# A change to a kernel

A Trainium2 kernel in Tile. Each change is traced through the code before it is run; then its result is given, and at the end why.

## The inputs

From the reference program:

~~~python
D_MODEL = 2048
BATCH = 1
SEQ = 256
DEPTH = 2
N_A = DEPTH // 2
N_B = DEPTH - N_A
MIX_W = D_MODEL
MEM_HEADS = 4
MEM_HEAD_DIM = 128
MEM_W = MEM_HEADS * MEM_HEAD_DIM
CHUNK = 128
G_HEADS = 12
G_DIM = 128
G_W = G_HEADS * G_DIM
MLA_HEADS = 12
NOPE_DIM = 128
ROPE_DIM = 64
V_DIM = 128
Q_RANK = 512
KV_RANK = 512
Q_BLOCK = 128
ROPE_THETA = 10000.0
D_FF = 5632
CONV_W = 3
EPS = 1e-6
kernel_name = "yoco_gmlp_mla_memxattn_convffn"
_drawn_inputs = setup_inputs
def setup_inputs(seed: int = 0) -> dict:
    key = jax.random.key(seed)
    ks = jax.random.split(key, 26)
    def nrm(k, shape, scale):
        return jax.random.normal(k, shape, jnp.float32) * scale
    def gain(k, shape):
        return 1.0 + 0.05 * jax.random.normal(k, shape, jnp.float32)
    D = D_MODEL
    return {
        "x": nrm(ks[0], (BATCH, SEQ, D), 1.0),
        "mem": nrm(ks[1], (BATCH, 256, D), 1.0),
        "positions": (jnp.arange(SEQ, dtype=jnp.int32)[None, :]
                      + jax.random.randint(ks[2], (BATCH, 1), 0, 1024, dtype=jnp.int32)),
        "g_mix": gain(ks[3], (DEPTH, D)),
        "g_ffn": gain(ks[4], (DEPTH, D)),
        "g_final": gain(ks[5], (D,)),
        "w_in_a": nrm(ks[6], (N_A, D, 2 * G_W + MEM_W), D ** -0.5),
        "g_v": gain(ks[7], (N_A, G_W)),
        "w_sp": nrm(ks[8], (N_A, G_HEADS, CHUNK, CHUNK), CHUNK ** -0.5),
        "b_sp": 1.0 + 0.1 * jax.random.normal(ks[9], (N_A, G_HEADS, CHUNK), jnp.float32),
        "g_kv": gain(ks[10], (D,)),
        "w_kv_a": nrm(ks[11], (D, KV_RANK + ROPE_DIM), D ** -0.5),
        "g_kv_lat": gain(ks[12], (KV_RANK,)),
        "w_in_b": nrm(ks[13], (N_B, D, Q_RANK + MEM_W), D ** -0.5),
        "g_q_lat": gain(ks[14], (N_B, Q_RANK)),
        "w_uq": nrm(ks[15], (N_B, Q_RANK, MLA_HEADS * (NOPE_DIM + ROPE_DIM)), Q_RANK ** -0.5),
        "w_uk": nrm(ks[16], (N_B, KV_RANK, MLA_HEADS, NOPE_DIM), KV_RANK ** -0.5),
        "w_uv": nrm(ks[17], (N_B, KV_RANK, MLA_HEADS, V_DIM), KV_RANK ** -0.5),
        "g_mem": gain(ks[18], (DEPTH, D)),
        "w_mem_kv": nrm(ks[19], (DEPTH, D, 2 * MEM_W), D ** -0.5),
        "w_out": nrm(ks[20], (DEPTH, MIX_W, D), MIX_W ** -0.5),
        "w_ffn_up": nrm(ks[21], (DEPTH, D, 2 * D_FF), D ** -0.5),
        "conv_w": nrm(ks[22], (DEPTH, CONV_W, 2 * D_FF), CONV_W ** -0.5),
        "conv_b": nrm(ks[23], (DEPTH, 2 * D_FF), 0.01),
        "w_ffn_down": nrm(ks[24], (DEPTH, D_FF, D), D_FF ** -0.5),
    }
def setup_inputs(seed=0):
    import zlib
    import numpy as np
    out = dict(_drawn_inputs(seed))
    spreads = {}
    factors = {'g_v': 3.061,
     'g_kv': 5.241,
     'g_kv_lat': 5.228,
     'g_q_lat': 8.0,
     'g_mem': 8.0,
     'conv_b': 6.249}
    for name, (base, spread) in spreads.items():
        noise = np.random.default_rng([zlib.crc32(name.encode()), seed]).standard_normal(out[name].shape)
        drawn = base * np.exp(spread * noise) if base else spread * noise
        out[name] = __import__('jax').numpy.asarray(drawn.astype(out[name].dtype))
    for name, factor in factors.items():
        out[name] = (out[name] * factor).astype(out[name].dtype)
    return out
~~~

## The kernel

This version passes the check below. Parts that the changes do not touch are left out, as marked.

~~~python
import math
from contextlib import ExitStack, nullcontext
import concourse.bass as bass
import concourse.tile as tile
from concourse import mybir
from concourse.masks import make_identity
F32 = mybir.dt.float32
F32R = mybir.dt.float32r
I32 = mybir.dt.int32
BF16 = mybir.dt.bfloat16
AF = mybir.ActivationFunctionType
ALU = mybir.AluOpType
AX = mybir.AxisListType
P = 128
D = 2048
S = 256
NB = D // P
GH = 12
GW = GH * 128
MH = 4
MW = 512
FF = 5632
FB = FF // P
QR = 512
KR = 512
ROPE = 64
HALF = ROPE // 2
THETA = 10000.0
EPS = 1e-6
FF_GROUPS = (4, 4, 3)
# ... lines 31 to 37 stand in the diff
    for _ in range(count):
        e = math.floor(math.log2(rest)) if rest > 0 else 0
        q = 2.0 ** (e - bits + 1)
        p = math.floor(rest / q) * q
        pieces.append(p)
        rest -= p
        if rest <= 0:
            break
    return pieces
def two_pi_pieces(scale, bits, count):
    from fractions import Fraction
    digits = Fraction(
        "6.283185307179586476925286766559005768394338798750211641949889184615632812572417997256069650684234136"
    ) * Fraction(scale)
    out = []
    rest = digits
    for _ in range(count):
        e = 0
        while Fraction(2) ** (e + 1) <= rest:
            e += 1
        while Fraction(2) ** e > rest:
            e -= 1
        q = Fraction(2) ** (e - bits + 1)
        p = (rest // q) * q
        out.append(float(p))
        rest -= p
    return out
class Kernel:
    def __init__(self, ctx, tc, t, out):
        self.tc, self.nc, self.t, self.out = tc, tc.nc, t, out
        self.ctx = ctx
        self.n = 0
        pool = lambda name, bufs=1, **k: ctx.enter_context(tc.tile_pool(name=name, bufs=bufs, **k))
        self.cp = pool("cp")
        self.wp = pool("wp")
        self.ap = pool("ap")
        self.ps = pool("ps", 8, space=bass.MemoryType.PSUM)
    def uid(self, s):
        self.n += 1
        return f"{s}_{self.n}"
    def psum(self, dt=F32):
        return self.ps.tile([P, 512], dt, tag="ps", name=self.uid("ps"))
    def tmp(self, pool, shape, tag, bufs=2, dt=F32):
        return pool.tile(shape, dt, tag=tag, name=self.uid(tag), bufs=bufs)
    def split_tile(self, tag, moves=False):
        w = self.wp.tile([P, 1088], F32R, tag=tag, name=self.uid(tag), bufs=4 if tag == "whi" else 5)
        return w[:, :1024] if moves else w[:, 19 : 19 + 1024]
    def chunk(self, src, nk, ncol, gains=None, heads=None, moves=False):
        nc, n = self.nc, nk * ncol
        raw = self.wp.tile([P, 1024], F32, tag="raw", name=self.uid("raw"), bufs=4)
        hi, lo = self.split_tile("whi", moves), self.split_tile("wlo", moves)
        view = lambda x: x[:, :n].rearrange("p (k c) -> p k c", k=nk)
        self.last_raw = nc.sync.dma_start(out=view(raw), in_=src).ins.name
        if heads is not None:
            s = view(raw).rearrange("p k (h c) -> p k h c", h=2)
            for c0, c1 in ((0, heads), (heads, ncol // 2)):
                o = lambda x: view(x)[:, :, 2 * c0 : 2 * c1].rearrange("p k (h c) -> p k h c", h=2)
                nc.scalar.activation(o(hi), s[:, :, :, c0:c1], AF.Copy)
                nc.vector.tensor_tensor(o(lo), s[:, :, :, c0:c1], o(hi).bitcast(F32), ALU.subtract)
            return view(hi), view(lo)
        if gains is None:
            nc.scalar.activation(hi[:, :n], raw[:, :n], AF.Copy)
            nc.vector.tensor_tensor(lo[:, :n], raw[:, :n], hi[:, :n].bitcast(F32), ALU.subtract)
        else:
            for k in range(nk):
                s = slice(k * ncol, (k + 1) * ncol)
                nc.scalar.activation(hi[:, s], raw[:, s], AF.Copy, scale=gains[k])
                nc.vector.scalar_tensor_tensor(
                    lo[:, s], raw[:, s], gains[k], hi[:, s].bitcast(F32), ALU.mult, ALU.subtract
                )
        return view(hi), view(lo)
    def stacked(self, src, nk, ncol, gains):
        nc, n = self.nc, nk * ncol
        raw, full = (self.wp.tile([P, 1024], F32, tag="raw", name=self.uid("raw"), bufs=4) for _ in range(2))
        nc.sync.dma_start(out=raw[:, :n].rearrange("p (k c) -> p k c", k=nk), in_=src)
        v3 = lambda x: x[:, :n].rearrange("p (k c) -> p k c", k=nk)
        g3 = gains.rearrange("p (k a) -> p k a", a=1).to_broadcast([P, nk, ncol])
        nc.vector.tensor_tensor(v3(full), v3(raw), g3, ALU.mult)
        blocks = []
        for i, tag in enumerate(("whi", "wlo")):
            w = self.split_tile(tag)
            half = slice(i * nk // 2, (i + 1) * nk // 2)
# ... lines 120 to 122 left out
            blocks += [w[:, j * P : (j + 1) * P] for j in range(nk // 2)]
        return blocks
# ... lines 125 to 134 left out
    def gemm_fm(self, src, kbs, nblk, rhs, evict, nk=2, gain=None, hooks={}):
        accs = [self.psum() for _ in range(nblk)]
        chunks = list(range(0, len(kbs), nk))
        def split(c):
            g = None if gain is None else [gain(kbs[c + i]) for i in range(nk)]
            hi, lo = self.chunk(src(kbs[c], nk), nk, nblk * P, g)
            jobs = []
            for b in range(nblk):
                cols = slice(b * P, (b + 1) * P)
# ... lines 144 to 147 left out
        for n, c in enumerate(chunks):
            self.mm_fm(split(c))
            for f in hooks.get(n, ()):
# ... lines 151 to 159 left out
    def gemm_tm(self, src, nkb, ncol, lhs, evict, nk=2, gain=None, hooks={}, late=0):
        accs = [self.psum() for _ in range(2)]
        nch = nkb // nk
        order = lambda *engines: self.tc.manual_schedule(engines=set(engines)) if late else nullcontext()
        ET = mybir.EngineType
        def half(c, tb, hi, lo, cols=slice(0, ncol)):
# ... lines 166 to 168 left out
        kept = []
        with order(ET.PE):
            for c in range(nch):
                g = None if gain is None else [gain(c * nk + i) for i in range(nk)]
# ... lines 173 to 176 left out
                else:
                    kept.append((c, hi, lo))
                for f in hooks.get(c, ()):
                    f()
            with order(ET.DVE, ET.Activation):
                if late:
                    evict(0, accs[0])
                for c, hi, lo in kept[:-1]:
                    half(c, 1, hi, lo)
                if late:
                    c, hi, lo = kept[-1]
                    half(c, 1, hi, lo, slice(0, ncol // 2))
                    evict(1, accs[1], 0)
                    rest, cols = self.psum(), slice(ncol // 2, ncol)
# ... lines 191 to 209 left out
    def rstd(self, out, sums, n, pool, tag):
# ... lines 211 to 215 left out
        nc.vector.tensor_scalar(v, sums, 1.0 / n, EPS, ALU.mult, ALU.add)
# ... lines 217 to 220 left out
        nc.vector.scalar_tensor_tensor(out, q, 1.5, r, ALU.add, ALU.mult)
# ... lines 222 to 225 left out
    def square_add(self, ssum, x, first, pool):
# ... lines 227 to 229 left out
        else:
            q = self.tmp(pool, [P, S], "sq", 2)
            nc.gpsimd.tensor_tensor(q, x, x, ALU.mult)
            nc.gpsimd.tensor_tensor(ssum, ssum, q, ALU.add)
# ... lines 234 to 260 left out
        raw = self.tmp(self.gp, [P, P], "graw", 2)
# ... lines 262 to 271 left out
        nc, (raw, r) = self.nc, rows
# ... lines 273 to 289 left out
    def rope_angles(self, rt):
# ... lines 291 to 300 left out
        for i, v in enumerate(INV_FREQ):
# ... lines 302 to 307 left out
        for scale, pieces in ((4096.0, two_pi_pieces(4096, 7, 9)), (1.0, two_pi_pieces(1, 10, 5))):
            nc.vector.tensor_scalar(k, ang, 1.0 / (2 * math.pi * scale), magic, ALU.mult, ALU.add)
            nc.vector.tensor_scalar(k, k, magic, None, ALU.subtract)
            for p in pieces:
                nc.vector.scalar_tensor_tensor(ang, k, -p, ang, ALU.mult, ALU.add)
        nc.vector.tensor_scalar(ang, ang, 3.1415925, -3.1415925, ALU.min, ALU.max)
        cos, sin = (self.tmp(rt, [P, S], "u", 2).rearrange("p (a j d) -> p a j d", a=2, j=4) for _ in range(2))
# ... lines 315 to 317 left out
        for j in range(4):
            nc.vector.tensor_scalar(cos[:, :, j, :], k, -2.0, 1.0, ALU.mult, ALU.add)
# ... lines 320 to 322 left out
    def rope_tables(self):
# ... lines 324 to 327 left out
        for i, x in enumerate(self.rope):
# ... lines 329 to 352 left out
    def token_rstd(self, part, pool, rt):
        sums = self.tmp(pool, [P, 2], "sums", 1)
        self.nc.vector.tensor_reduce(sums, part, AX.X, ALU.add)
        self.rstd(rt, sums, D, self.cp, "rt")
# ... lines 357 to 364 left out
    def start(self):
# ... lines 366 to 370 left out
        self.kT = [keep(pool, "kT", i).rearrange("p (h s) -> p h s", h=MH) for i, pool in enumerate((self.mk, self.cp))]
        self.mv = [keep(pool, "mv", i).rearrange("p (a c) -> p a c", a=2) for i, pool in enumerate((self.mk, self.cp))]
# ... lines 373 to 375 left out
        with tc.tile_pool(name="st", bufs=1) as st:
# ... lines 377 to 390 left out
            def xput(k):
                sq = xsum if k == 0 else self.tmp(st, [P, 512], "junk", 2).rearrange("p (k s) -> p k s", k=2)
                keep(nc.scalar.activation(sq, self.x[:, k : k + 2, :], AF.Square))
                if k:
                    keep(nc.vector.tensor_tensor(xsum, xsum, sq, ALU.add))
# ... lines 396 to 398 left out
                if k == NB - 2:
                    nc.vector.tensor_tensor(self.ssum, xsum[:, 0], xsum[:, 1], ALU.add)
# ... lines 401 to 409 left out
            def idle(n):
                acc = self.psum()
                for _ in range(n):
                    nc.tensor.matmul(acc[:, :P], self.ones, self.ones, start=True, stop=True)
            def first_keys(evict):
                src = self.rows(t["w_mem_kv"][0], 0, MW)
                mem = t["mem"][0].rearrange("(a p) c -> p a c", p=P)
                accs = [self.psum() for _ in range(MH)]
                chunks = []
                def tokens(k0, k1):
                    c = slice(k0 * P, k1 * P)
                    nc.sync.dma_start(out=mtok[:, :, c], in_=mem[:, :, c])
                def weights(n=2):
                    raw = self.wp.tile([P, 1024], F32, tag="raw", name=self.uid("raw"), bufs=4)
# ... lines 424 to 427 left out
                def split(k):
                    ch, c, g = chunks[k // 2], slice(k % 2 * MW, (k % 2 + 1) * MW), self.gain("g_mem", k)
# ... lines 430 to 434 left out
                def products(k):
                    _, hi, lo = chunks[k // 2]
                    for n, (w, x) in enumerate(((hi, mhl[:, k, :S]), (lo, mhl[:, k, :S]), (hi, mhl[:, k, S:]))):
                        for b, acc in enumerate(accs):
# ... lines 439 to 471 left out
                for b, acc in enumerate(accs):
# ... lines 473 to 514 left out
    def memory_split(self, l, h, q, keys, rest):
# ... lines 516 to 519 left out
        for tb in range(2):
            c = slice(tb * P, (tb + 1) * P)
# ... lines 522 to 524 left out
    def memory_scores(self, parts, pool):
        nc = self.nc
        acc = self.psum()
        k, q, _ = parts
        for sb in range(2):
            c, o = slice(sb * P, (sb + 1) * P), slice(S + sb * P, S + (sb + 1) * P)
# ... lines 531 to 546 left out
    def memory_turn(self, p, pool, bufs=2):
# ... lines 548 to 556 left out
        nc.vector.tensor_tensor(pT[:, 512:], acc, pT[:, :512].bitcast(F32), ALU.subtract)
        return pT
    def memory_out(self, h, v, pT, hl):
        o = self.psum()
        for mb in range(2):
            c, m = (slice(mb * P, (mb + 1) * P), slice(S + mb * P, S + (mb + 1) * P)), slice(mb * S, (mb + 1) * S)
            self.three(o[:, :S], (v[:, c[0]], v[:, c[1]]), (pT[:, m], pT[:, 512:][:, m]), mb == 0, mb == 1)
        self.split(hl[:, GH + h, :], o[:, :S])
    def add_residual(self, j, acc):
        nc, x = self.nc, self.x
        nc.vector.tensor_tensor(x[:, j, :], acc[:, :S], x[:, j, :], ALU.add)
    def halves(self):
        tiles = [self.ap.tile([P, NB // 2, 512], F32R, tag=f"xhl{i}", name=self.uid("xhl")) for i in range(2)]
        self.hl_tiles = tiles
        return [tiles[k // (NB // 2)][:, k % (NB // 2), :] for k in range(NB)]
    def new_hl(self):
        self.xhl = self.halves()
        self.ssum = self.tmp(self.cp, [P, S], "ssum", 2)
    def next_operand(self, j, gain):
        x = self.x[:, j, :]
        if gain is None:
            self.split(self.xhl[j], x)
        else:
            self.split_gain(self.xhl[j], x, gain)
        self.square_add(self.ssum, x, j == 0, self.cp)
    def w_out(self, l, hl, order, hooks={}, done=lambda: None):
        def group(g):
            def evict(b, acc):
                if g == 0 and b == 0:
                    self.new_hl()
                self.add_residual(4 * g + b, acc)
                self.next_operand(4 * g + b, self.gain("g_ffn", l * NB + 4 * g + b))
            src = self.rows(self.t["w_out"][l], g * 512, 512)
            self.gemm_fm(src, order, 4, lambda k: hl[:, k, :], evict, hooks=hooks if g == 0 else {})
        for g in range(4):
            group(g)
            if g == 0:
                done()
    def behind(self, ins):
        engine = ins.ins.engine
        if engine in self.chain:
            order = mybir.DependencyInfo(mybir.DependencyClass.NoSync, mybir.DependencyReason.DATA)
            self.tc.add_manual_dep(ins.ins, self.chain[engine], order, reason="behind")
        self.chain[engine] = ins.ins.name
        return ins
    def parts(self, w, hi, lo):
        self.behind(self.nc.scalar.activation(hi, w, AF.Copy))
        self.behind(self.nc.vector.tensor_tensor(lo, w, hi.bitcast(F32), ALU.subtract))
    def plain_pair(self, raws):
        out = []
        for raw in raws:
            out.append((self.split_tile("whi", True), self.split_tile("wlo", True)))
            self.parts(raw, *out[-1])
        return out
    def early_sums(self, dn, pairs, pool):
        order = mybir.DependencyInfo(mybir.DependencyClass.NoSync, mybir.DependencyReason.DATA)
        add = lambda o, a, b: self.tc.keep_in_program_order(self.nc.vector.tensor_tensor(o, a, b, ALU.add))
        left, right = slice(0, 512), slice(512, 1024)
        sums, inner = {}, pairs[:2]
        def load(out, in_):
            ins = self.nc.sync.dma_start(out=out, in_=in_)
            self.tc.add_manual_dep(ins.ins, self.last_raw, order, reason="behind")
        def loads(k):
            if k not in inner:
                sums[k] = [self.tmp(pool, [P, 1024], "xs", 2) for _ in range(2)]
            elif k == inner[0]:
                tile = self.ap.tile([P, 2, 2, 1024], F32, tag="xT", name=self.uid("sums"))
                for i, m in enumerate(inner):
                    sums[m] = tile[:, i, 0], tile[:, i, 1]
            t13, t24 = sums[k]
            x, y = (dn[(2 * k + i) * P : (2 * k + i + 1) * P] for i in range(2))
            load(out=t13, in_=x[:, :1024])
            load(out=t24[:, left], in_=y[:, 512:1024])
            load(out=t24[:, right], in_=y[:, :512])
        def adds(k):
            t13, t24 = sums[k]
            add(t13[:, left], t13[:, left], t13[:, right])
            add(t13[:, right], t13[:, right], t24[:, left])
            add(t24[:, left], t24[:, left], t13[:, left])
            add(t24[:, right], t24[:, right], t24[:, left])
# ... lines 637 to 654 stand in the diff
            return [(hi[:, c], lo[:, c]) for c in (left, right)]
        b21, b22 = halves(y)
        t2, t4 = halves(t24)
        t1, t3 = halves(t13)
        one = self.tmp(pool, [P, 1024], "src", 1, F32R)
        b11 = one[:, left], one[:, right]
        self.parts(x[:, left], *b11)
        return b21, b22, t4, t2, t1, t3, b11
    def down_phase(self, dn, col, order, fast, lhs, rhs, pool, fp, between, evict, finish, late=0, late_gains=None, hooks={}, sums={}):
        mm = self.nc.tensor.matmul
        names = ("m1", "m5", "m6", "m7"), ("e00", "e01", "e10", "e11")
        acc = {n: self.psum() for group in (names[::-1] if fast else names[1:]) for n in group}
        left, right = slice(0, 512), slice(512, 1024)
        todo = {n: 0 for n in acc}
        for k in order:
            for n in ("m1", "m5", "m6", "m7", "e00", "e01", "e10") if k in fast else names[1]:
                todo[n] += 1 if k in fast else 2
        total = dict(todo)
        def three(n, x, w, out=None, ends=None):
            (xh, xl), (wh, wl) = x, w
            start, stop = (todo[n] == total[n], todo[n] == 1) if ends is None else ends
            todo[n] -= 1
            o = acc[n] if out is None else out
            mm(o, xh, wh, start=start, stop=False)
            mm(o, xh, wl, start=False, stop=False)
            mm(o, xl, wh, start=False, stop=stop)
        def plain(k, ws, tb, half, **kw):
# ... lines 682 to 690 stand in the diff
                    raw = self.tmp(fp, [P, 1024], "gate", 2)
                else:
                    raw = self.wp.tile([P, 1024], F32, tag="raw", name=self.uid("raw"), bufs=4)
# ... lines 694 to 704 stand in the diff
            else:
                ws = self.plain_pair(raws)
                if n < len(order) - late:
                    for tb in range(2):
                        for half in range(2):
                            plain(k, ws, tb, half)
                else:
                    kept.append((k, ws))
            for f in hooks.get(n, ()):
                f()
        if not late:
            for tb in range(2):
                for half in range(2):
                    evict(tb, half, acc[f"e{tb}{half}"])
            return
        ET = mybir.EngineType
        with self.tc.manual_schedule(engines={ET.PE, ET.DVE, ET.Activation}):
            for half in range(2):
                for k, ws in kept:
                    plain(k, ws, 0, half)
                evict(0, half, acc[f"e0{half}"])
            for k, ws in kept:
                plain(k, ws, 1, 0)
            evict(1, 0, acc["e10"], meanwhile=lambda: finish(0))
            for k, ws in kept[:-1]:
                plain(k, ws, 1, 1)
            k, ws = kept[-1]
            e, rest = acc["e11"], self.psum()
            for i, (wh, wl) in enumerate(ws):
                three("e11", lhs(2 * k + i, 1), (wh[:, 512:768], wl[:, 512:768]), out=e[:, :256], ends=(False, i == 1))
            evict(1, 1, e, 0)
            for i, (wh, wl) in enumerate(ws):
                three("e11", lhs(2 * k + i, 1), (wh[:, 768:], wl[:, 768:]), out=rest[:, 256:], ends=(i == 0, i == 1))
            evict(1, 1, rest, 1)
            finish(1)
    def ffn(self, l, to_tokens, tokens):
        nc, t = self.nc, self.t
        rb = self.tmp(self.cp, [P, S], "rbc", 2)
        xhl, ssum = self.xhl, self.ssum
        first = {3: [lambda: self.rstd_bc(rb, ssum, D)]}
        up, down = t["w_ffn_up"][l], t["w_ffn_down"][l]
        with self.tc.tile_pool(name=self.uid("ff"), bufs=1) as fp:
            g0 = 0
            for part, ng in enumerate(FF_GROUPS):
                h = self.ap.tile([P, NB * 512], F32R, tag="big", name=self.uid("h"))
                last = part == len(FF_GROUPS) - 1
                phases = FF_FAST[ng]
                fast = phases[0][0]
                parts7, o = {}, 0
                for k in fast:
                    n = 896 if k in phases[1][0] else 1024
                    forms = []
                    for _ in range(2):
                        inside = o + n <= NB * 512
                        forms.append(h[:, o : o + n] if inside else tokens.place()[:, :n])
                        o += n if inside else 0
                    parts7[k] = forms
                places = [h[:, i : i + 1024] for i in range(o, NB * 512 - 1023, 1024)]
                plain = {}
                for k in range(2 * ng):
                    if k not in fast:
                        plain[k] = places.pop(0) if places else tokens.place()
                block = lambda b: plain[b // 2][:, b % 2 * 512 : (b % 2 + 1) * 512]
                def conv(b, acc):
                    a = self.scaled(self.tmp(fp, [P, S], "a", 2), acc, rb)
                    c = self.tmp(fp, [P, S], "c", 3)
                    w = lambda j: self.cT[:, l, j, b : b + 1]
                    nc.scalar.activation(c, a, AF.Identity, scale=w(2), bias=w(3))
                    nc.vector.scalar_tensor_tensor(c[:, 1:], a[:, : S - 1], w(1), c[:, 1:], ALU.mult, ALU.add)
                    nc.vector.scalar_tensor_tensor(c[:, 2:], a[:, : S - 2], w(0), c[:, 2:], ALU.mult, ALU.add)
                    return c
                dn = down[g0 * 512 : (g0 + ng) * 512]
                sums, ahead_hooks, sum_hooks = self.early_sums(dn, FF_EARLY[ng], tokens.pool)
                quarters = {}
                for g in range(g0, g0 + ng):
                    gate = self.tmp(fp, [P, 4, S], "gate", 2)
                    def eg(b, acc):
                        c = conv(4 * g + b, acc)
                        nc.scalar.activation(gate[:, b, :], c, AF.Silu)
                    def ev(b, acc):
# ... lines 785 to 787 left out
                        if n // 2 not in fast:
# ... lines 789 to 829 left out
                for ph in range(2):
                    extra = tokens.begin(ph, last)
                    self.down_phase(
                        dn, 1024 * ph, phases[ph][1], phases[ph][0], lhs, rhs, tokens.pool, fp, tokens.between, tokens.evict, tokens.finish, sums={} if ph else sums, **extra
# ... lines 834 to 842 left out
    def layer_a(self):
# ... lines 844 to 847 left out
        with ExitStack() as ctx:
# ... lines 849 to 852 left out
            slots = lambda: la.tile([P, 3136], F32R, tag="slots", name=self.uid("slots"), bufs=1)
# ... lines 854 to 856 left out
            def spatial_load():
# ... lines 858 to 860 left out
                blocks = t["w_sp"][0].rearrange("g (m i) (q j) -> q i g m j", i=32, j=32)
                for q in range(4):
                    o = raw[32 * q : 32 * (q + 1), :GW].rearrange("i (b j) -> i b j", j=32)
                    nc.sync.dma_start(out=o, in_=blocks[q].rearrange("i g m j -> i (g m) j"))
# ... lines 865 to 871 left out
            for c in range(3):
                def evz(tb, acc):
                    cols = slice(c * 512, (c + 1) * 512)
# ... lines 875 to 879 left out
            nc.vector.tensor_reduce(vt, vs, AX.X, ALU.add)
# ... lines 881 to 883 left out
            def gates(g0):
                for g in range(g0, g0 + 3):
                    acc = self.psum()
                    cols = slice(g * P, (g + 1) * P)
                    for n in range(2):
                        nc.tensor.matmul(acc[:, n * P : (n + 1) * P], vn[:, n, cols], wT[:, g, :], start=True, stop=True)
                    for n in range(2):
                        nc.vector.scalar_tensor_tensor(
                            vn[:, n, cols], acc[:, n * P : (n + 1) * P], self.gain("g_v", g), bb[:, g, :], ALU.mult, ALU.add
# ... lines 893 to 932 left out
    def layer_b(self):
# ... lines 934 to 942 left out
        with tc.tile_pool(name="lb", bufs=1) as lb:
# ... lines 944 to 948 left out
            lt = ctx.enter_context(tc.tile_pool(name="lt", bufs=1))
# ... lines 950 to 954 left out
            for h in range(2):
                for a in range(2):
                    for n in range(2):
                        nc.gpsimd.tensor_tensor(b5[:, n, h, a, :], i4[:, 0, (a + n) % 2, :], i4[:, 1, (a + n) % 2, :], ALU.add)
            def latent(name):
                lat = lt.tile([P, 4, S], F32, name=name)
                sums = lt.tile([P, S], F32, name=name + "s")
                def evict(b, acc):
                    self.scaled(lat[:, b, :], acc, rb)
                    self.square_add(sums, lat[:, b, :], b == 0, self.cp)
                def finish(dst, n, gain):
                    r = self.tmp(lt, [P, S], "lr", 2)
                    self.rstd_bc(r, sums, n)
# ... lines 968 to 971 left out
            def rotate(dst, a):
# ... lines 973 to 975 left out
                for i in range(4):
                    q, o = (slice(k * HALF, (k + 1) * HALF) for k in (i, i ^ 1))
# ... lines 978 to 987 left out
            for k, wb in enumerate(self.stacked(self.rows(wkv, KR, ROPE)(0, NB), NB, ROPE, self.gain("g_kv", 0, NB))):
# ... lines 989 to 991 left out
            def rotate_key():
# ... lines 993 to 999 left out
                for j in range(2):
                    r = slice(j * ROPE, (j + 1) * ROPE)
                    nc.gpsimd.tensor_tensor(kr[r, j, :], m[r, :], n[r, :], ALU.add)
# ... lines 1003 to 1014 left out
            def values(c):
                def ev(tb, acc):
                    cols = slice(c * 512, (c + 1) * 512)
# ... lines 1018 to 1026 left out
            def queries(pr):
                accs = [self.psum() for _ in range(3)]
                src = self.rows(wuq, pr * 2 * HD, 2 * HD)
                for c in range(0, 4, 2):
                    hi, lo = self.chunk(src(c, 2), 2, 2 * HD, heads=128)
                    jobs = []
                    for j, a in enumerate(accs):
                        cols = slice(j * P, (j + 1) * P)
# ... lines 1035 to 1054 left out
            def scores(pr):
                bank = [self.psum() for _ in range(2)]
# ... lines 1057 to 1065 left out
            def softmax(h, sc):
# ... lines 1067 to 1069 left out
                part = (slice(0, P), slice(P, 3 * P))
                for qb in range(2):
                    nc.vector.tensor_tensor_reduce(
                        out=p[:, part[qb]], in0=sc[qb], in1=self.mask[:, (1 - qb) * P :], scale=1.0, scalar=-3.0e38,
                        op0=ALU.add, op1=ALU.max, accum_out=mx[:, qb : qb + 1],
# ... lines 1075 to 1084 left out
            def turn(h):
                p = pa.pop(h)
# ... lines 1087 to 1093 left out
            def attend(h):
                pT, last = pa.pop(h)
                o = self.psum()
                cols = slice(h * P, (h + 1) * P)
# ... lines 1098 to 1108 left out
            def mout(h):
                self.memory_out(h, parts[h][2], pm.pop(h), hl)
# ... lines 1111 to 1146 left out
        with tc.tile_pool(name="mid", bufs=1) as mid:
# ... lines 1148 to 1151 left out
class Tokens:
    places = ("hx0", 0), ("hx1", 0), ("hx2", 0), ("hx3", 0)
    def __init__(self, kernel, pool):
        self.k, self.nc, self.pool = kernel, kernel.nc, pool
        self.xt = pool.tile([P, 2, D], F32, name="xt")
        self.held = [self.hold(tag) for tag, _ in self.places]
        for tag, (owner, n) in [(t, h) for (t, _), h in zip(self.places, self.held)] + [("src", (pool, 1024))]:
            if owner is pool:
                pool.tile([P, n], F32R, tag=tag, name=kernel.uid(tag), bufs=1)
        self.sums = pool.tile([P, 2, 5], F32, name="fsums")
        self.waiting = []
# ... lines 1163 to 1168 left out
    def turn(self, r):
        k, nc = self.k, self.nc
        xs = k.tmp(self.pool, [P, 2, NB, 32], "xs", 2)
        ins = nc.vector.transpose(out=xs, in_=k.x.rearrange("p k (a r j) -> p a k r j", a=2, j=32)[:, :, :, r, :])
        k.tc.keep_in_program_order(ins)
        o = self.xt[32 * r : 32 * (r + 1)].rearrange("j a (k q i) -> j q (a k) i", q=4, i=32)
        for q in range(4):
            nc.sync.dma_start(out=o[:, q], in_=xs[32 * q : 32 * (q + 1)].rearrange("j a k i -> j (a k) i"))
# ... lines 1177 to 1188 left out
    def between(self, accs):
        for i, acc in enumerate(accs):
            self.nc.scalar.activation(self.staged[:, self.ph, i, :], acc, AF.Copy)
        self.waiting.append(self.ph)
    def combine(self, ph):
        xt, m = self.xt, self.staged[:, ph]
        tt = lambda *a: self.k.tc.keep_in_program_order(self.nc.vector.tensor_tensor(*a))
        n1, n2 = (slice((2 * ph + i) * 512, (2 * ph + i + 1) * 512) for i in range(2))
        tt(m[:, 2], m[:, 2], m[:, 0], ALU.subtract)
        tt(m[:, 3], m[:, 3], m[:, 2], ALU.add)
        tt(xt[:, 0, n1], xt[:, 0, n1], m[:, 0], ALU.add)
        tt(xt[:, 1, n1], xt[:, 1, n1], m[:, 3], ALU.subtract)
        tt(xt[:, :, n2], xt[:, :, n2], m[:, 1:2].to_broadcast([P, 2, 512]), ALU.add)
        tt(xt[:, :, n2], xt[:, :, n2], m[:, 2:4], ALU.add)
    def deferred(self):
        waiting, self.waiting = self.waiting, []
        return {2 + 3 * i: [lambda ph=ph: self.combine(ph)] for i, ph in enumerate(waiting)}
    def added(self, tb, half, acc, c0=0, n=512):
        j = 2 * self.ph + half
        o = self.xt[:, tb, j * 512 + c0 : j * 512 + c0 + n]
        self.nc.vector.tensor_tensor(o, acc[:, c0 : c0 + n], o, ALU.add)
# ... lines 1210 to 1218 left out
class Inner(Tokens):
# ... lines 1220 to 1222 left out
    def evict(self, tb, half, acc):
        j, o = self.added(tb, half, acc)
        if self.last:
            junk = self.quarters()[:, :512]
            self.nc.scalar.activation(junk, o, AF.Square, accum_out=self.sums[:, tb, j : j + 1])
# ... lines 1228 to 1239 left out
    def done(self):
        k, nc = self.k, self.nc
        total = self.sums[:, :, 4]
        def squares():
            nc.vector.tensor_reduce(total, self.sums[:, :, :4], AX.X, ALU.add)
# ... lines 1245 to 1248 left out
class Last(Tokens):
# ... lines 1250 to 1263 left out
    def gains(self, n):
        c = slice(512 * n, 512 * (n + 1))
        g = self.k.t["g_final"].rearrange("(o d) -> o d", o=1)[:, c].to_broadcast([P, 512])
        self.k.behind(self.nc.sync.dma_start(out=self.gb[:, c], in_=g))
    def evict(self, tb, half, acc, piece=None, meanwhile=lambda: None):
        k, nc, xt, sums = self.k, self.nc, self.xt, self.sums
        c0, n = (0, 512) if piece is None else (256 * piece, 256)
        j, o = self.added(tb, half, acc, c0, n)
        c = slice(j * 512 + c0, j * 512 + c0 + n)
# ... lines 1273 to 1277 left out
        if piece == 1:
            nc.vector.tensor_tensor_reduce(
                out=junk[:, :n], in0=o, in1=o, scale=-0.5 / D, scalar=one(part), op0=ALU.mult, op1=ALU.add, accum_out=one(v)
            )
        else:
            nc.scalar.activation(junk[:, :n], o, AF.Square, accum_out=sums[:, tb, j : j + 1])
# ... lines 1284 to 1288 left out
        if j == 2:
            nc.vector.tensor_reduce(one(part), sums[:, tb, 0:3], AX.X, ALU.add)
            nc.vector.tensor_scalar(one(part), one(part), -0.5 / D, -0.5 * EPS, ALU.mult, ALU.add)
# ... lines 1292 to 1294 left out
        if j == 3:
            if piece != 1:
                total = one(part) if piece == 0 else one(v)
                nc.vector.tensor_scalar(total, sums[:, tb, 3:4], -0.5 / D, one(part), ALU.mult, ALU.add)
# ... lines 1299 to 1303 left out
            nc.vector.scalar_tensor_tensor(one(r), one(q), 1.5, one(r), ALU.add, ALU.mult)
    def finish(self, tb):
        nc, y, rows, r = self.nc, self.xt[:, tb, :], slice(tb * P, (tb + 1) * P), self.r[:, tb : tb + 1]
# ... lines 1307 to 1333 left out
~~~

## The check

Each version is built for the chip and then run in the instruction-level simulator with its race detector on. The run must end, and the outputs must be finite and agree with the reference within bounds. A version can fail by a data race, a semaphore race, a deadlock, NaN or inf, wrong values, a read of memory that it has not written, or a refusal by the build. The simulator fills memory that was never written with NaN and refuses most reads of bytes that still belong to an earlier tile. Tile gives a tile its slot at its first write; tiles of one tag take their slots in the order in which the code first writes them, while other ready work may be reordered; a deadlock over slots is found when the kernel is built. The race detector takes semaphore waits and drains, with what follows from them, as order. Queue order serves between TensorE's matmuls and transposes, except in the row-tile case below; on another engine it does not order a compute instruction's write after an earlier compute instruction's read, whatever the distance. It also counts as data races, when nothing orders them, two engines on one PSUM bank and 32-partition quadrant, reads included; two matmuls from different row tiles of one tiling mode into one bank and quadrant; and two Pool instructions in which different Q7 cores both read or both write the same 16 partitions, the cores being counted from each operand's start partition. A wait on an engine's compute instruction covers its earlier compute instructions. Most reads of SBUF or PSUM bytes last written under another tensor's name are refused, padding included.

## Change 1, to the kernel above

~~~diff
--- before.py
+++ after.py
@@ -31,7 +31,7 @@
 FF_EARLY = {4: (2, 6, 5), 3: (1, 2, 3)}
 FF_FAST = {
     4: (((2, 3, 4, 6, 5), (0, 1, 2, 5, 7, 3, 6, 4)), ((2, 3, 4, 6), (0, 1, 2, 5, 3, 4, 7, 6))),
-    3: (((1, 2, 3, 4), (0, 1, 2, 5, 3, 4)), ((), (0, 1, 2, 3, 4, 5))),
+    3: (((1, 2, 3), (0, 1, 2, 4, 3, 5)), ((), (0, 1, 2, 3, 4, 5))),
 }
 def exact_pieces(value, bits, count):
     pieces, rest = [], value
@@ -637,18 +637,20 @@
         a, b, c = pairs
         ahead = {0: [lambda: loads(c)], 3: [lambda: adds(c)]}
         return sums, ahead, {0: [lambda: loads(a)], 3: [lambda: adds(a), lambda: loads(b)], 6: [lambda: adds(b)]}
+    def late_sums(self, raws, pool):
+        left, right = slice(0, 512), slice(512, 1024)
+        x, y = raws
+        t13, t24 = [self.tmp(pool, [P, 1024], "xs", 2) for _ in range(2)]
+        add = lambda o, a, b: self.behind(self.nc.vector.tensor_tensor(o, a, b, ALU.add))
+        add(t13[:, left], x[:, left], x[:, right])
+        add(t13[:, right], x[:, right], y[:, right])
+        add(t24[:, left], t13[:, left], y[:, right])
+        add(t24[:, right], t24[:, left], y[:, left])
+        return t13, t24
     def fast_pair(self, raws, pool, sums):
         left, right = slice(0, 512), slice(512, 1024)
         x, y = raws
-        if sums is None:
-            t13, t24 = [self.tmp(pool, [P, 1024], "xs", 2) for _ in range(2)]
-            add = lambda o, a, b: self.behind(self.nc.vector.tensor_tensor(o, a, b, ALU.add))
-            add(t13[:, left], x[:, left], x[:, right])
-            add(t13[:, right], x[:, right], y[:, right])
-            add(t24[:, left], t13[:, left], y[:, right])
-            add(t24[:, right], t24[:, left], y[:, left])
-        else:
-            t13, t24 = sums
+        t13, t24 = sums
         def halves(w):
             hi, lo = self.split_tile("whi", True), self.split_tile("wlo", True)
             self.parts(w, hi, lo)
@@ -682,9 +684,9 @@
             cols = (left, right)[half]
             for i, (wh, wl) in enumerate(ws):
                 three(f"e{tb}{half}", lhs(2 * k + i, tb), (wh[:, cols], wl[:, cols]), **kw)
-        kept = []
+        kept, ready = [], {}
         last_fast = [k for k in order if k in fast][-1:]
-        for n, k in enumerate(order):
+        def prepare(n, k):
             raws = []
             for i in range(2):
                 if n % 3 == (2 if col else 1) and n > 1:
@@ -694,11 +696,16 @@
                 c = 512 if k in sums and i == 0 else 1024
                 self.behind(self.nc.sync.dma_start(out=raw[:, :c], in_=dn[(2 * k + i) * P : (2 * k + i + 1) * P, col : col + c]))
                 raws.append(raw)
+            ready[k] = raws, (sums[k] if k in sums else self.late_sums(raws, pool)) if k in fast else None
+        for n, k in enumerate(order):
+            for m in range(n + 1 if n else 0, min(n + 2, len(order))):
+                prepare(m, order[m])
+            raws, blocks = ready.pop(k)
             if late_gains is not None and 2 <= n:
                 late_gains(n - 2)
             if k in fast:
                 names7 = "e00", "e01", "e10", "m6", "m5", "m7", "m1"
-                for name, q, w in zip(names7, (1, 6, 2, 5, 4, 3, 0), self.fast_pair(raws, pool, sums.get(k))):
+                for name, q, w in zip(names7, (1, 6, 2, 5, 4, 3, 0), self.fast_pair(raws, pool, blocks)):
                     three(name, rhs(k, q), w)
                 if k in last_fast:
                     between([acc[m] for m in names[0]])
~~~

### Trace

1. The diff, hunk by hunk.
 - `FF_FAST[3]`: phase 0 fast set becomes (1,2,3), order (0,1,2,4,3,5); phase 1 is unchanged.
 - The inline adds of `fast_pair` move to `late_sums`: two tiles of tag "xs" (bufs=2, `tokens.pool`), four DVE adds through `behind`. `fast_pair` only unpacks its `sums`.
 - The raw loads become `prepare(n, k)`, which also calls `late_sums` and stores the result in `ready`.
 - The loop prepares trip n+1 before it uses trip n. Tags touched: "raw" (4), "gate" (2), "xs" (2). Engines touched: the sync queue's and DVE's `chain`. No PSUM bank or matmul order is altered except through the new `FF_FAST` row.

2. Loop range by hand. `range(n + 1 if n else 0, min(n + 2, len(order)))` gives n=0: 0,1; n=1: 2; n=4: 5; n=7 with eight entries: range(8,8), empty. Each position is prepared exactly once and popped once, so no KeyError and no missing load.

3. Is the new `FF_FAST[3]` consistent? The order holds 0..5 once each. Early pairs are (1,2,3), all in the fast set, so every fast pair of phase 0 has early sums. `todo` counts come from the same `fast` and `order`: m1 gets 3 triples, e00 gets 3·1 + 3·2 = 9, and the uses match. `last_fast` is [3], position 4, after the last use of m1. In `parts7` the phase 1 fast set is empty, so n=1024, two forms per pair: 6 tiles, o=6144; `places` yields two more 1024 blocks in 8192. Plain pairs are 0,4,5: two fit and one goes to `tokens.place()`, of which `Tokens.places` names four. The old row had 8 forms filling h and plain 0,5 in two places. No overflow is visible here; the lines that fill the forms (785 to 829) are left out.

4. Partial loads. `c = 512 if k in sums and i == 0 else 1024`: with early sums only x's left half is loaded. `fast_pair` reads x[:, left] and all of y, so no unwritten bytes are read. For late pairs `k in sums` is false and x is loaded in full, which covers the read of `x[:, right]` in `late_sums`. The arithmetic of the four adds is the old one.

5. Raw slots. In phase 1 (`col` = 1024), positions 2 and 5 use "gate"; the rest use "raw". Position n holds two raws while n+1 is loaded: at most four live. The load of n+1 waits for the release of n-1 or older, whose readers come earlier in every chain. Gate pairs at 2 and 5 never overlap. The sync queue's chain is loads in position order, so no cycle arises there.

6. The "xs" tag has only two slots, and one fast pair fills both. Can two pairs with "xs" sums be live together? Take phase 0 of the 4 row: order (0,1,2,5,7,3,6,4), early (2,6,5). `inner` = pairs[:2] = (2,6) lie in the "xT" tile, and 5 lies in "xs". Late pairs are 3 at position 5 and 4 at position 7. `late_sums` for pair 3 is traced at n=4, after pair 5 was split at n=3. `late_sums` for pair 4 is traced at n=6, after pair 3 was split at n=5. So each new pair of sums comes after the old readers; this phase is free of the question.

7. Phase 1 of the same row: `sums={} if ph else sums`, so all fast pairs are late. Fast is (2,3,4,6), order (0,1,2,5,3,4,7,6). Positions: pair 2 at 2, pair 5 plain at 3, pair 3 at 4, pair 4 at 5, pair 7 plain at 6, pair 6 at 7.
 - n=1: `prepare(2, 2)` writes xs tiles A, B. n=2: `prepare(3, 5)` adds nothing to xs; `fast_pair` splits A, B.
 - n=3: `prepare(4, 3)` writes C, D in the slots of A, B. Plain pair 5 is then split.
 - n=4: `prepare(5, 4)` calls `late_sums` first. It takes E, F under the same tag. Only afterwards does `fast_pair(raws, pool, blocks)` read C and D, by `halves(t24)` and `halves(t13)`.

8. Can E get a slot? Its first write is `add(t13[:, left], x[:, left], x[:, right])` for pair 4. Both slots belong to C and D, and a slot is released only after all accessors of its tile. The accessors of C and D include `self.parts(w, hi, lo)`, whose DVE half is `self.behind(self.nc.vector.tensor_tensor(lo, w, hi.bitcast(F32), ALU.subtract))`.

9. Could the scheduler move the split of pair 3 ahead of the add for pair 4? They are independent in data, and ready work may be reordered. But `behind` adds a NoSync dependence from each DVE instruction to `self.chain[engine]`, the one traced before it. The add of pair 4 is traced first, so the subtractions on D and C are chained behind it. The cycle is: add into E waits for release of C or D; that release waits for their subtraction; that subtraction sits behind the add into E. Any clearing of `chain` on left-out lines would have to fall between these calls, and the printed calls from `prepare` to `fast_pair` contain no such statement (`late_gains` is None or issues sync DMAs only).

10. Does a third slot or other place exist? `self.tmp(pool, [P, 1024], "xs", 2)` passes bufs=2, and `pool` is `tokens.pool` in both calls. `turn` uses the same tag with 2 as well. The old code wrote pair 4's sums inside its own `fast_pair`, after pair 3's splits, so the cycle is new.

11. Other places. In the 3 row, phase 1 has no fast pair, and phase 0 has only early ones, so `late_sums` does not run. The new adds are DVE fp32 SBUF to SBUF on legal tiles, with every operand starting at partition 0. The Trainium skill's page on VectorE warns of stale same-engine reads without a wait; Tile tracks these reads of t13 and t24 itself.

12. Weighing: the first group of the first FFN has ng=4, so its phase 1 is built in any run. The slot cycle of steps 7 to 9 holds on every schedule and should be found when the kernel is built. No other fault appeared. The forecast is a deadlock over the "xs" slots.

Verdict before the run: it deadlocks (chance of passing: 3 in 100).

### Result

The version deadlocked.

~~~text
DeadlockException: Deadlock detected!
Tile xs_1006_6995 (needed by I-6997, InstTensorTensor from kernel.py::644) is waiting for a slot of tag 'xs' of pool 'mid' (bufs=2); all of that tag's slots are held by xs_998_6953, xs_999_6954.
Tile raw_1024_7077 (needed by I-7078, InstDMACopy from kernel.py::697) is waiting for a slot of tag 'raw' of pool 'wp' (bufs=4); all of that tag's slots are held by raw_1015_7037, raw_1016_7039, raw_996_6949, raw_997_6951.
If the tiles on a line above must be live at the same time, raise bufs= for their tag or give some of them another tag.
  line 1337, in kernel: with tile.TileContext(nc, schedule_with_timeline_sim=True) as tc, ExitStack() as ctx:
~~~

## Trying a fix

Steps 7 to 9 found this fault: xs_1006, written by I-6997 at line 644, is pair 4's first sum, and xs_998 and xs_999 are pair 3's. The raw_1024 line follows from it. Pair 4's adds must be traced behind pair 3's splits; its loads can stay ahead.

~~~diff
--- before.py
+++ after.py
@@ -697,8 +697,16 @@
                 self.behind(self.nc.sync.dma_start(out=raw[:, :c], in_=dn[(2 * k + i) * P : (2 * k + i + 1) * P, col : col + c]))
                 raws.append(raw)
-            ready[k] = raws, (sums[k] if k in sums else self.late_sums(raws, pool)) if k in fast else None
+            ready[k] = [raws, sums.get(k)]
+        def complete(k):
+            if k in fast and ready[k][1] is None:
+                ready[k][1] = self.late_sums(ready[k][0], pool)
         for n, k in enumerate(order):
             for m in range(n + 1 if n else 0, min(n + 2, len(order))):
                 prepare(m, order[m])
+            complete(k)
+            following = order[n + 1 : n + 2]
+            if k not in fast or k in sums:
+                for m in following:
+                    complete(m)
             raws, blocks = ready.pop(k)
             if late_gains is not None and 2 <= n:
@@ -706,5 +714,8 @@
             if k in fast:
                 names7 = "e00", "e01", "e10", "m6", "m5", "m7", "m1"
-                for name, q, w in zip(names7, (1, 6, 2, 5, 4, 3, 0), self.fast_pair(raws, pool, blocks)):
+                splits = self.fast_pair(raws, pool, blocks)
+                for m in following:
+                    complete(m)
+                for name, q, w in zip(names7, (1, 6, 2, 5, 4, 3, 0), splits):
                     three(name, rhs(k, q), w)
                 if k in last_fast:
~~~

Pair 4's adds now follow both splits of pair 3 in the DVE chain, so the two "xs" slots can be released. Its loads still run ahead, with four raw tiles live at most. Late sums after a plain or early-summed pair stay ahead; no printed order puts a late pair directly behind early sums in "xs". No tile is added. The remaining risk is a fault on left-out lines under the new fast row of three, which the build had not yet reached. Chance of passing: 85 in 100.

The patched version passed the check.

The pass confirms that tracing pair 4's adds after pair 3's splits removes the cycle, and shows no second fault behind it; the patched version was not run on a chip. The patch cures the fault. In the printed orders it gives up one thing: pair 4's sums no longer precede pair 3's splits. Early sums in "xs" followed directly by a late pair would still deadlock, but no printed row has that order.

## Why change 1 failed

The check's slot rule decides the case: tiles of one tag are first written in code order, and a slot is free only after its old tile's last reader. `behind` puts those readers after the new first write. That the chain closes the cycle is read from the code, since the message names only the slot holders. Before the change, `fast_pair` made pair 4's sums only after pair 3's splits.

On a chip. The build stops while the instructions are being ordered, so no program exists and nothing reaches a chip.

The trace in hindsight. Steps 7 to 9 decided it, and they hold. The name counter confirms the place: raws 996 and 997, sums 998 and 999, four split tiles, two "gate" tiles 1004 and 1005, then xs_1006, which fits position 5 of phase 1, where "gate" is used. Step 9 rested partly on a guess about left-out lines, that `late_gains` "is None or issues sync DMAs only"; the printed `gains` fits it. The result settles the doubt whether something clears `chain` in between. Step 3's space count for the 3 row depends on left-out lines; the patched version keeps that row and passes.

To carry over. When a preparation step is moved one loop trip ahead and its instructions are chained in trace order, walk each processing order for adjacent entries that both take the same tag, and compare the tiles live together with `bufs`. If the older tiles' readers are chained behind the newer tile's first write and no slot is left for that tile, the slots deadlock.
